# A change to a kernel

A Trainium2 kernel in Tile. Each change is traced through the code before it is run; then its result is given, and at the end why.

## The inputs

From the reference program:

~~~python
D_MODEL = 1024
BATCH = 1
SEQ = 256
DEPTH = 2
GRID_W = 64
CTX_LEN = 256
CHUNK = 128
Q_BLOCK = 128
ROPE_BASE = 10000.0
EPS = 1e-6
BRANCH_DIM = D_MODEL // 2
N_BRANCH = 4
CONV_DIM = BRANCH_DIM
CONV_WIDTH = 31
SSM_INNER = BRANCH_DIM
SSM_HEAD_DIM = 64
SSM_HEADS = SSM_INNER // SSM_HEAD_DIM
SSM_GROUPS = 2
SSM_STATE = 128
SSM_CONV = 5
SSM_XBC = SSM_INNER + 2 * SSM_GROUPS * SSM_STATE
RET_HEADS = 4
RET_QK_DIM = 64
RET_INNER = BRANCH_DIM
RET_V_DIM = RET_INNER // RET_HEADS
MLA_HEADS = 8
MLA_NOPE = 64
MLA_ROPE = 32
MLA_V = BRANCH_DIM // MLA_HEADS
MLA_Q_RANK = 384
MLA_KV_RANK = 256
MLA_INNER = MLA_HEADS * MLA_V
FFN_DIM = ((8 * D_MODEL // 3 + 255) // 256) * 256
IN_SPLITS = (
    2 * CONV_DIM,
    SSM_INNER, SSM_XBC, 2 * SSM_HEADS,
    RET_HEADS * RET_QK_DIM, RET_HEADS * RET_QK_DIM, RET_INNER, RET_INNER,
    MLA_Q_RANK, MLA_KV_RANK, MLA_ROPE,
    N_BRANCH * D_MODEL,
)
N_IN = sum(IN_SPLITS)
kernel_name = 'hybrid_gated_parallel_dit_block'
~~~

The reference program's inputs, by name, type and shape:

~~~text
x: float32 [1, 256, 1024]
c: float32 [1, 1024]
ctx: float32 [1, 256, 1024]
c_ctx: float32 [1024]
w_ada: float32 [2, 1024, 6144]
b_ada: float32 [2, 6144]
norm1_g: float32 [2, 1024]
norm2_g: float32 [2, 1024]
w_in: float32 [2, 1024, 8880]
conv_w: float32 [2, 31, 512]
conv_b: float32 [2, 512]
conv_ln_g: float32 [2, 512]
conv_ln_b: float32 [2, 512]
ssm_conv_w: float32 [2, 5, 1024]
ssm_conv_b: float32 [2, 1024]
ssm_dt_bias: float32 [2, 2, 8]
ssm_a_log: float32 [2, 2, 8]
ssm_d: float32 [2, 8]
ssm_norm_g: float32 [2, 512]
ret_decay: float32 [2, 2, 4]
ret_gn_g: float32 [2, 512]
ret_gn_b: float32 [2, 512]
mla_q_norm_g: float32 [2, 384]
mla_kv_norm_g: float32 [2, 256]
mla_w_uq: float32 [2, 384, 768]
mla_w_ukv: float32 [2, 256, 1024]
w_branch: float32 [2, 4, 512, 1024]
w_out: float32 [2, 1024, 1024]
w_ffn_in: float32 [2, 1024, 5632]
w_ffn_out: float32 [2, 2816, 1024]
final_norm_g: float32 [1024]
~~~

## The kernel

This version passes the check below. Parts that the changes do not touch are left out, as marked.

~~~python
import itertools
from collections import deque
from contextlib import ExitStack
import numpy as np
import concourse.bass as bass
import concourse.tile as tile
from concourse import mybir
from concourse._compat import with_exitstack
F32 = mybir.dt.float32
F32R = mybir.dt.float32r
I32 = mybir.dt.int32
AF = mybir.ActivationFunctionType
ALU = mybir.AluOpType
AX = mybir.AxisListType
D = 1024
KD = D // 128
SEQ = 256
T = 512
L = 2
GRID_W = 64
EPS = 1e-6
CW = 31
FFN = 2816
KF = FFN // 128
ALL = slice(None)
NSLOT = 70
NRAW, NBUF = 6, 3
NLOAD, AHEAD = 3, 2
NMM = 4
FP = ("m", "sr")
MIX = ("smr c", "smr c")
LOOK = (7e3, 3e3)
PACE = (1.4, 1.5)
GATES = (2, 16)
SIZES = (1024, 512, 1024, 16, 256, 256, 512, 512, 384, 256, 32, 4096)
OFF = {}
# ... lines 37 to 40 left out
PCOL = {}
# ... lines 42 to 47 left out
NPAR = _o
CCOL = {}
# ... lines 50 to 54 left out
NCON = _o
def ffn_groups(l):
    return [(0, 11), (11, 22)] if l == 0 else [(0, 22)]
def n_blocks():
    return L * (70 * KD + 18 + 16 + 128 + 64 + 3 * KD * KF + 32) + (L - 1) * (64 + 11 * KD)
NCHUNK = (n_blocks() + 7) // 8
def ar(o, n=128):
    return np.arange(o, o + n)
def heads(first, n, stride, off, size):
    return np.concatenate([stride * h + off + np.arange(size) for h in range(first, first + n)])
class Wide(tuple):
    pass
class Slots:
    def __init__(self, pool, n):
        self.pool, self.free, self.of, self.k = pool, deque(range(n)), {}, 0
        self.half, self.users = {}, {}
    def _slot(self, shape, dtype):
        i = self.free.popleft()
        self.k += 1
        return i, self.pool.tile(shape, dtype, tag=f"s{i}", name=f"u{self.k}", bufs=1)
# ... lines 75 to 91 left out
    def pair(self, n):
        return self([128, n], F32R), self([128, n], F32R)
    def wide(self, n):
        t = self([128, 2 * n], F32R)
        w = Wide((t[:, 0:n], t[:, n:2 * n]))
        w.both = t
        return w
    def put(self, *ts):
        for t in ts:
            t = t.both if isinstance(t, Wide) else t
            if isinstance(t, (tuple, list)):
                self.put(*t)
                continue
            i = self.of.pop(id(t))[0]
            self.users[i] -= 1
            if self.users[i] == 0:
                for d, (j, _) in list(self.half.items()):
                    if j == i:
                        del self.half[d]
                self.free.append(i)
@with_exitstack
def trunk(ctx: ExitStack, tc: tile.TileContext, xin: bass.AP, cin: bass.AP, par: bass.AP, con: bass.AP,
          w_ada: bass.AP, wst: bass.AP, out: bass.AP, wlist: list):
    nc = tc.nc
    V, G = nc.vector, nc.gpsimd
# ... lines 117 to 119 left out
        def activation(o, *a, **k):
            clk["act"] += 130 + 0.85 * width(o)
            nc.scalar.activation(o, *a, **k)
        @staticmethod
        def copy(o, i):
            clk["act"] += 130 + 0.85 * width(o)
            nc.scalar.copy(o, i)
    who = {"now": 0, "last": None}
    class PE:
        @staticmethod
        def _place(i):
            if who["now"]:
                if who["last"] is not None:
                    tc.add_manual_dep(i.ins, who["last"].ins.name,
                                      mybir.DependencyInfo(mybir.DependencyClass.NoSync, mybir.DependencyReason.DATA),
                                      reason="no sooner than its place in the program")
            else:
                who["last"] = i
        @staticmethod
        def matmul(*a, **k):
            PE._place(nc.tensor.matmul(*a, **k))
        @staticmethod
        def transpose(*a, **k):
            PE._place(nc.tensor.transpose(*a, **k))
    PS = bass.MemoryType.PSUM
    cpool = ctx.enter_context(tc.tile_pool(name="const", bufs=1))
    ppool = ctx.enter_context(tc.tile_pool(name="par", bufs=2))
    wpool = ctx.enter_context(tc.tile_pool(name="w", bufs=NBUF))
    upool = ctx.enter_context(tc.tile_pool(name="u", bufs=1))
    small = ctx.enter_context(tc.tile_pool(name="small", bufs=4))
    psm = ctx.enter_context(tc.tile_pool(name="psm", bufs=NMM, space=PS))
    psx = ctx.enter_context(tc.tile_pool(name="psx", bufs=8 - NMM, space=PS))
    U = Slots(upool, NSLOT)
    dpool = ctx.enter_context(tc.tile_pool(name="dram", bufs=1, space=bass.MemoryType.DRAM))
    spill = dpool.tile([128, KD, SEQ], F32, name="spill")
    cnt = [0]
    def nm(s):
        cnt[0] += 1
        return f"{s}_{cnt[0]}"
    def mm():
        return psm.tile([128, 512], F32, tag="mm", name=nm("mm"))
    def mx():
        return psx.tile([128, 512], F32, tag="mx", name=nm("mx"))
    def sm(shape, tag, dtype=F32, bufs=2):
        return small.tile(shape, dtype, tag=tag, name=nm(tag), bufs=bufs)
    def width(o):
        n_ = 1
        for d_ in o.shape[1:]:
            n_ *= d_
        return n_
    def stt(o, i0, s, i1, op0, op1):
        clk["dve"] += 65 + 1.17 * width(o)
        V.scalar_tensor_tensor(out=o, in0=i0, scalar=s, in1=i1, op0=op0, op1=op1)
    def tt(o, i0, i1, op):
        clk["dve"] += 65 + 1.1 * width(o)
        V.tensor_tensor(out=o, in0=i0, in1=i1, op=op)
    def red(o, i, op):
        clk["dve"] += 65 + 1.15 * width(i)
        V.tensor_reduce(out=o, in_=i, axis=AX.X, op=op)
    def ts(o, i0, s1, op0, s2=None, op1=None):
        clk["dve"] += 65 + 0.8 * width(o)
        if op1 is None:
            V.tensor_scalar(out=o, in0=i0, scalar1=s1, scalar2=None, op0=op0)
        else:
            V.tensor_scalar(out=o, in0=i0, scalar1=s1, scalar2=s2, op0=op0, op1=op1)
    MUL, ADD, SUB, MAX = ALU.mult, ALU.add, ALU.subtract, ALU.max
    def split(hi, lo, src, scale=None):
        if scale is None:
            A.copy(hi, src)
            tt(lo, src, hi.bitcast(F32), SUB)
        else:
            A.activation(hi, src, AF.Copy, scale=scale)
            stt(lo, src, scale, hi.bitcast(F32), MUL, SUB)
    def mm3(o, ah, al, bh, bl, start, stop):
        clk["pe"] += 1.26 * width(o)
        PE.matmul(o, ah, bh, start=start, stop=False, skip_group_check=True)
        PE.matmul(o, ah, bl, start=False, stop=False, skip_group_check=True)
        PE.matmul(o, al, bh, start=False, stop=stop, skip_group_check=True)
    clk = {"pe": 0.0, "dve": 0.0, "act": 0.0}
    def mmx(o, a, b, start, stop):
        if len(a) == 2:
            mm3(o, a[0], a[1], b[0], b[1], start, stop)
        else:
            clk["pe"] += 1.68 * width(o)
            PE.matmul(o, a[0], b[0], start=start, stop=stop, skip_group_check=True)
    def mmp(o, c, a, b, start, stop):
        clk["pe"] += 2 * 0.94 * width(b[0])
        for e in range(2):
            r = slice(64 * e, 64 * e + 64)
            PE.matmul(o[r, c], a[:, r], b[e], start=start, stop=stop, tile_position=(0, 64 * e), skip_group_check=True)
    def cut(op, *idx):
        return tuple(t[idx] for t in op)
# ... lines 212 to 233 left out
    c_raw = cpool.tile([128, KD, 2], F32, name="c_raw")
    A.dma_start(c_raw, cin)
    nres = CCOL["delta"][0]
    cons = cpool.tile([128, nres], F32, name="cons")
    A.dma_start(cons[:, 0:128], con[:, 0:128])
    def C(n):
        o, s = CCOL[n]
        return cons[:, o:o + s]
    params = []
    for l in range(L):
        t = cpool.tile([128, NPAR], F32, name=f"par{l}")
# ... lines 245 to 247 left out
    one = cpool.tile([128, 1], F32, name="one")
    G.memset(one, 1.0)
    cs = cpool.tile([128, KD, 32], F32, name="cs")
    G.memset(cs, 0.0)
    pick = cpool.tile([128, 2, 32], F32, name="pick")
# ... lines 253 to 255 left out
    ct = cpool.tile([128, KD, 2], F32, name="ct")
    A.activation(ct, c_raw, AF.Tanh, scale=0.5)
    stt(ct, ct, 1.0, c_raw, ADD, MUL)
    ts(cs[:, :, 0:2], ct, 0.5, MUL)
    W = {"ahead": AHEAD, "pos": 0, "dma": 0, "split": 0, "raw": {}, "hl": {}}
    def w_load(chunk):
        while W["dma"] <= min(chunk, NCHUNK - 1):
            t = wpool.tile([128, 1024], F32, tag="raw", name=nm("raw"), bufs=NRAW)
            nc.sync.dma_start(t, wst[W["dma"]])
            W["raw"][W["dma"]] = t
            W["dma"] += 1
    def w_ensure(chunk):
        while W["split"] <= min(chunk + W["ahead"], NCHUNK - 1):
            c = W["split"]
            w_load(c + NLOAD)
            hi = wpool.tile([128, 1024], F32R, tag="whi", name=nm("whi"))
            lo = wpool.tile([128, 1024], F32R, tag="wlo", name=nm("wlo"))
            with tc.high_priority():
                raw_ = W["raw"].pop(c)
                A.copy(hi, raw_)
                for o_ in (0, 512):
                    tt(lo[:, o_:o_ + 512], raw_[:, o_:o_ + 512], hi[:, o_:o_ + 512].bitcast(F32), SUB)
            W["hl"][c] = (hi, lo)
            W["hl"].pop(c - 8, None)
            W["split"] += 1
    def w_take(blocks, align=1):
        W["pos"] = (W["pos"] + align - 1) // align * align
        pos = W["pos"]
        wlist.append((pos, blocks))
        W["pos"] += len(blocks)
        return pos
    def w_block(b, n=1):
        w_ensure(b // 8)
        hi, lo = W["hl"][b // 8]
        o = (b % 8) * 128
        return hi[:, o:o + 128 * n], lo[:, o:o + 128 * n]
    def linear(arr, nk, cols, X, N, k0=0, c0=0):
        pos = w_take([(arr, k0 + k, cols) for k in range(nk)])
        ps = mm()
        c = slice(c0, c0 + N)
        for k in range(nk):
            wh, wl = w_block(pos + k)
            mm3(ps[:, c], wh, wl, X[k][0][:, c], X[k][1][:, c], k == 0, k == nk - 1)
        return ps
    def linear_wide(arr, nk, cols, X, k0=0):
        pos = w_take([(arr, k0 + k, cols) for k in range(nk)])
        ps = mm()
        clk["pe"] += 1.26 * SEQ * nk
        for k in range(nk):
            wh, wl = w_block(pos + k)
            PE.matmul(ps, wh, X[k].both, start=k == 0, stop=False, skip_group_check=True)
            PE.matmul(ps[:, 0:SEQ], wl, X[k][0], start=False, stop=k == nk - 1, skip_group_check=True)
        return ps[:, 0:SEQ], ps[:, SEQ:2 * SEQ]
    def linears_by_stream(specs, X, n):
# ... lines 310 to 313 left out
        for s in range(n):
            c = slice(s * SEQ, (s + 1) * SEQ)
            for i, ps in enumerate(pss):
                for k in range(KD):
                    wh, wl = w_block(pos[i] + k)
# ... lines 319 to 323 left out
    mods = [ppool.tile([128, 48, 2], F32, tag="mod", name=f"mod{l}") for l in range(L)]
    def ada_finish(l, c0, w, ps):
        sb, n = U([128, w]), w // 128
        A.copy(sb, ps[:, 0:w])
        p2 = mx()
        for b in range(n):
            PE.transpose(p2[:, b * 128:(b + 1) * 128], sb[:, b * 128:(b + 1) * 128], ident)
        U.put(sb)
        o, t0 = PCOL["bada"][0], c0 // 128
        bd = params[l][:, o + t0:o + t0 + 4 * n]
        tt(mods[l][:, t0:t0 + 4 * n, :].rearrange("p (j b) s -> p j b s", j=4),
           p2[:, 0:w].rearrange("p (b j m) -> p j b m", b=n, j=4)[:, :, :, 0:2],
           bd.rearrange("p (j b) -> p j b", j=4).unsqueeze(3).to_broadcast([128, 4, n, 2]), ADD)
    def ada_load(l, c0, w):
        tl = []
        for k in range(KD):
            for o in range(c0, c0 + 4 * w, 512):
                t = U([128, 512])
                nc.sync.dma_start(t, w_ada[l, k * 128:(k + 1) * 128, o:o + 512])
                tl.append(t)
        return tl
    def ada_now(l, c0, w, tl):
        ps, n = mx(), w // 128
        for k in range(KD):
            for j in range(4):
                o = j * w % 512
                PE.matmul(ps[32 * j:32 * j + 32, 0:w], cs[:, k, :], tl[k * n + j * w // 512][:, o:o + w], start=k == 0,
                          stop=k == KD - 1, tile_position=(0, 32 * j), skip_group_check=True)
            U.put(tl[k * n:(k + 1) * n])
        ada_finish(l, c0, w, ps)
    def ada_steps(l, c0, streams):
        w, acc, some = 256, {}, 2 // len(streams)
        for k0 in range(0, KD, some):
            tl = []
            for k in range(k0, k0 + some):
                t = wpool.tile([128, 1024], F32, tag="raw", name=nm("raw"), bufs=NRAW)
                nc.sync.dma_start(t, w_ada[l, k * 128:(k + 1) * 128, c0:c0 + 1024])
                tl.append((k, t))
            yield
            for (k, t), s, h in itertools.product(tl, streams, range(2)):
                th, c = t[:, 512 * h:512 * h + 512], cs[:, k, s:s + 1]
                if k == 0:
                    acc[s, h] = U([128, 512])
                    ts(acc[s, h], th, c, MUL)
                else:
                    stt(acc[s, h], th, c, acc[s, h], MUL, ADD)
        yield
        ps = mx()
        who["now"] += 2
        for i, s in enumerate(streams):
            for j in range(4):
                PE.matmul(ps[32 * j:32 * j + 32, 0:w], pick[:, s, :], acc[s, j // 2][:, j % 2 * w:j % 2 * w + w],
                          start=i == 0, stop=i == len(streams) - 1, tile_position=(0, 32 * j), skip_group_check=True)
        who["now"] -= 2
        for t in acc.values():
            U.put(t)
        ada_finish(l, c0, w, ps)
        yield
    def rsqrt(v, shape):
        y, s, ti = sm(shape, "rs_y"), sm(shape, "rs_s"), sm(shape, "rs_i", I32)
        with tc.high_priority():
            ts(ti, v.bitcast(I32), 1, ALU.logical_shift_right)
            ts(y.bitcast(I32), ti, -1, MUL, 0x5F3759DF, ADD)
            tt(s, y, y, MUL)
            tt(s, s, v, MUL)
# ... lines 389 to 394 left out
    def tok_sums(sums, N):
        nb = N // 128
        p = mx()
        for i, tiles in enumerate(sums):
            for b in range(nb):
                for j, t in enumerate(tiles):
                    PE.matmul(p[:, i * nb + b:i * nb + b + 1], t[:, b * 128:(b + 1) * 128], one, start=j == 0,
                              stop=j == len(tiles) - 1, skip_group_check=True)
        return p[:, 0:len(sums) * nb].rearrange("p (i b) -> p i b", b=nb)
    def rstd_of(sums, N, n, merge=True):
        shape = [128, len(sums), N // 128]
        if merge:
            r = sm(shape, "toks")
            for i, tiles in enumerate(sums):
                if len(tiles) == 2:
                    t = tiles.pop()
# ... lines 411 to 415 left out
                red(r[:, i, :], p[:, :N].rearrange("p (b t) -> p b t", t=128), ADD)
            ts(r, r, 1.0 / n, MUL, EPS, ADD)
            return rsqrt(r, shape)
        r = sm(shape, "toks")
        ts(r, tok_sums(sums, N), 1.0 / n, MUL, EPS, ADD)
        return rsqrt(r, shape)
    def bcast(r, N):
        p = mx()
        for b in range(N // 128):
            PE.transpose(p[:, b * 128:(b + 1) * 128], r[:, b:b + 1].to_broadcast([128, 128]), ident)
        return p
    def sq_add(acc, src, N):
        t = U([128, N])
        A.activation(t[:, :N], src, AF.Square)
        acc = acc or []
        if len(acc) < 2:
            return acc + [t]
        tt(acc[0][:, :N], acc[0][:, :N], acc[1][:, :N], ADD)
        U.put(acc[1])
        return [acc[0], t]
    def stats(acc):
        rs = rstd_of([acc], SEQ, D, False)
        U.put(acc)
        return bcast(rs[:, 0, :], SEQ)
    def modulation(l, gname, ct0):
        o, _ = PCOL[gname]
        a = sm([128, KD, 2], "moda")
        stt(a, mods[l][:, ct0 + 8:ct0 + 16, :], 1.0, params[l][:, o:o + 8].unsqueeze(2).to_broadcast([128, 8, 2]), ADD, MUL)
        return a, mods[l][:, ct0:ct0 + 8, :]
    def norm_apply(hx, src, s, rb, ab):
        c = slice(s * SEQ, (s + 1) * SEQ)
        for k in range(KD):
            y = U([128, SEQ])
            hi, lo = hx[k]
            b = ab[1][:, k, s:s + 1]
            stt(y, src[k][:, c], ab[0][:, k, s:s + 1], rb[:, 0:SEQ], MUL, MUL)
            A.activation(hi[:, c], y, AF.Identity, bias=b)
            stt(lo[:, c], y, b, hi[:, c].bitcast(F32), ADD, SUB)
            U.put(y)
    fill = deque()
    def filler(n=1):
        for _ in range(n):
            while fill:
                try:
                    next(fill[0])
                    break
                except StopIteration:
                    fill.popleft()
    def interleave(lin, others, lookahead):
        gens, done = [lin, *others], set()
# ... lines 466 to 489 left out
    for k in range(KD):
        for s in range(2):
            accs[s] = sq_add(accs[s], xs[k][:, s * SEQ:(s + 1) * SEQ], SEQ)
    rbs = [stats(a_) for a_ in accs]
    tl = ada_load(0, 0, 512)
    w_load(1)
    nc.sync.dma_start(cons[:, 128:], con[:, 128:nres])
    ada_now(0, 0, 512, tl)
    for c0 in range(2048, 6144, 1024):
        fill.append(ada_steps(0, c0, (0, 1)))
    ab = modulation(0, "n1g", 0)
    hx = [U.pair(T) for _ in range(KD)]
# ... lines 502 to 504 left out
    for l in range(L):
        last = l == L - 1
        ns = 1 if last else 2
        N = SEQ * ns
        nb = N // 128
# ... lines 510 to 512 left out
        def P(n, i=0, w=1):
            o, _ = PCOL[n]
            return prm[:, o + i:o + i + w]
        if not last:
            for c0 in range(0, 5120, 1024):
                fill.append(ada_steps(l + 1, c0, (0, 1) if c0 < 2048 else (0,)))
        convw = ppool.tile([128, 4 * CW], F32, tag="convw", name=nm("convw"))
        ts(convw, P("convw", 0, 4 * CW), 0.5, MUL)
        dpar = ppool.tile([128, 24], F32, tag="dpar", name=nm("dpar"))
        ts(dpar[:, 0:4], P("ssmd", 0, 4), 0.5, MUL)
        ts(dpar[:, 4:8], P("ssmg", 0, 4), 0.5, MUL)
        ts(dpar[:, 8:12], P("lnb", 0, 4), 0.5, MUL)
        na = ppool.tile([128, 16], F32, tag="na", name=nm("na"))
        A.activation(na, P("alog", 0, 16), AF.Exp)
        ts(na, na, -1.0, MUL)
        lg = ppool.tile([128, 4, 8], F32, tag="lg", name=nm("lg"))
        A.activation(lg[:, 0, :], P("rdec", 0, 8), AF.Exp)
        ts(lg[:, 1, :], lg[:, 0, :], -256.0, MUL)
        ts(lg[:, 2, :], lg[:, 0, :], -1.0, MUL)
        br, R, E = {}, {}, {}
        def win(name, i, n, cols=None):
            return linear(("w_in", l), KD, ar(OFF[name] + 128 * i) if cols is None else cols, hx, n)
        def silu2(ps_, n):
            t_ = U([128, n])
            with tc.high_priority():
                A.activation(t_[:, :n], ps_[:, :n], AF.Tanh, scale=0.5)
                stt(t_[:, :n], t_[:, :n], 1.0, ps_[:, :n], ADD, MUL)
            return t_
        def taps(dst, src, n, w0, nt, b):
            s_ = n // SEQ
            dv, sv = (t_[:, :n].rearrange("p (s t) -> p s t", s=s_) for t_ in (dst, src))
            h_ = nt // 2
            ts(dst[:, :n], src[:, :n], w0(h_), MUL, b, ADD)
            yield
            for d in [x for m in range(1, h_ + 1) for x in (m, -m)]:
                a_, b_ = max(0, -d), SEQ - max(0, d)
                stt(dv[:, :, a_:b_], sv[:, :, a_ + d:b_ + d], w0(h_ + d), dv[:, :, a_:b_], MUL, ADD)
                yield
        def lin():
# ... lines 552 to 554 left out
            def zs():
                for i in range(4):
                    R["z", i] = silu2(win("z", i, N), N)
                    yield f"+z{i}"
# ... lines 559 to 578 left out
            for name, nt, n, gn in (("ckv", 2, T, "kvng"), ("cq", 3, N, "qng")):
                a_ = None
                for i in range(nt):
                    ps = win(name, i, n)
                    t = U([128, n])
                    with tc.high_priority():
                        A.copy(t[:, :n], ps[:, :n])
                    a_ = sq_add(a_, t[:, :n], n)
                    R[name, i] = t
                    yield None
                R[name] = rank_norm(name, nt, n, gn, a_)
                yield f"+{name}"
            if not last:
# ... lines 592 to 616 left out
            for b in range(4):
                m, t = sm([128, 4], "vmean"), U([128, 512])
                pvv = pv[b].rearrange("p (h v) -> p h v", h=4)
                red(m, pvv, ADD)
                ts(m, m, 1.0 / 128, MUL)
                tt(t.rearrange("p (h v) -> p h v", h=4), pvv, m.unsqueeze(2).to_broadcast([128, 4, 128]), SUB)
                R["rv", b] = operand(fr, t, [128, 512])
            yield "+rv"
            mg = [None] * 8
            for h in range(4):
                R["rg", h] = silu2(win("rg", h, N), N)
                yield f"+rg{h}"
            order = (1, 3, 2, 0)
            gates, todo = deque(), deque((i, f) for i in order for f in range(8))
            def gate(ahead):
                while todo and len(gates) < ahead:
                    i_, f_ = todo.popleft()
                    pg = win("gate", 8 * i_ + f_, N)
                    t_ = U([128, N])
                    A.activation(t_[:, :N], pg[:, :N], AF.Tanh, scale=0.5)
                    gates.append(t_)
                    yield
            yield from gate(GATES[l])
            for n, i in enumerate(order):
                yield f"br{i}"
                bx = []
                for t in br[i]:
                    hi, lo = U.pair(N)
                    split(hi[:, :N], lo[:, :N], t[:, :N], 0.5 if i in (0, 2) else None)
                    U.put(t)
                    bx.append((hi, lo))
                for f in range(8):
                    yield from gate(GATES[l] + 1 if n < 3 else len(todo))
                    t = gates.popleft()
                    pb = linear(("w_branch", l, i), 4, ar(128 * f), bx, N)
                    with tc.high_priority():
                        stt(t[:, :N], t[:, :N], 1.0, pb[:, :N], ADD, MUL)
                        if n == 0:
                            mg[f] = t
                        else:
                            tt(mg[f][:, :N], mg[f][:, :N], t[:, :N], ADD)
                            U.put(t)
                    if n == 3:
                        t = mg[f]
                        if f == 7:
                            U.put(hx)
                        hi, lo = U.pair(N)
                        split(hi[:, :N], lo[:, :N], t[:, :N], 0.5)
                        U.put(t)
                        mg[f] = (hi, lo)
                    filler()
                    yield None
                U.put(bx)
            R["mo"] = mg
        def ssm():
            yield "misc"
            misc = R["misc"]
            p = mx()
            for b in range(4):
                PE.transpose(p[:, b * 16:(b + 1) * 16], misc[0:16, b * 128:(b + 1) * 128], ident[0:16, 0:16])
            tmp = U([128, 8, 4, 16])
            z, e, q, s2, la = (tmp[:, i] for i in range(5))
            cum, dt = tmp[:, 5:8], sm([128, 4, 16], "dt", bufs=1)
            tt(z, p[:, 0:64].rearrange("p (b h) -> p b h", b=4), P("dtb", 0, 16).unsqueeze(1).to_broadcast([128, 4, 16]), ADD)
            stt(e, z, -1.0, z, MUL, MAX)
            A.activation(e, e, AF.Exp, scale=-1.0)
            ts(q, e, 2.0, ADD)
            V.reciprocal(q, q)
            tt(e, e, q, MUL)
            tt(s2, e, e, MUL)
            ts(q, s2, 1.0 / 17, MUL)
            for d in (15, 13, 11, 9, 7, 5, 3):
                stt(q, q, 1.0 / d, s2, ADD, MUL)
            stt(e, q, 1.0, e, ADD, MUL)
            ts(z, z, 0.0, MAX)
            stt(dt, e, 2.0, z, MUL, ADD)
            tt(la, dt, na.unsqueeze(1).to_broadcast([128, 4, 16]), MUL)
            p = mx()
            for i, mname in enumerate(("triu", "tril", "ones")):
                PE.matmul(p[:, 64 * i:64 * i + 64], C(mname), la.rearrange("p b h -> p (b h)"), start=True, stop=True,
                          skip_group_check=True)
            A.copy(cum, p[:, 0:192].rearrange("p (i b h) -> p i b h", i=3, b=4))
            lc, std, nlc, st = (sm([128, 4, 16], n_, bufs=1) for n_ in ("lc", "std", "nlc", "st"))
            ld = sm([128, 4, 16], "ld", bufs=1)
            ts(ld, dt, 1e-37, MAX)
            A.activation(ld, ld, AF.Ln)
            V.tensor_copy(lc[:, :, 0:8], cum[:, 0, :, 0:8])
            V.tensor_copy(lc[:, :, 8:16], cum[:, 1, :, 8:16])
            tt(st[:, :, 0:8], cum[:, 1, :, 0:8], la[:, :, 0:8], SUB)
            tt(st[:, :, 8:16], cum[:, 0, :, 8:16], la[:, :, 8:16], SUB)
            tot = cum[:, 2]
            ts(nlc, lc, -1.0, MUL)
            tt(std, ld, st, ADD)
            ac, eq = (sm([128, 2, 16], n_, bufs=1) for n_ in ("ac", "eq"))
            V.tensor_copy(ac, std[:, 2:4, :])
            tt(ac[:, 0, 0:8], std[:, 2, 0:8], tot[:, 3, 0:8], ADD)
            tt(ac[:, 1, 8:16], std[:, 3, 8:16], tot[:, 2, 8:16], ADD)
            V.tensor_copy(eq, lc[:, 0:2, :])
            tt(eq[:, 1, 0:8], lc[:, 1, 0:8], tot[:, 0, 0:8], ADD)
            tt(eq[:, 0, 8:16], lc[:, 0, 8:16], tot[:, 1, 8:16], ADD)
            p, p2 = mx(), mx()
            for b in range(nb):
                PE.transpose(p[0:16, b * 128:(b + 1) * 128], lc[:, b, :], ident)
            for b in range(2):
                PE.transpose(p2[0:16, b * 128:(b + 1) * 128], eq[:, b, :], ident)
            U.put(tmp)
            r1, r2 = U([16, N]), U([16, 256])
            A.copy(r1[:, :N], p[0:16, :N])
            A.copy(r2, p2[0:16, :SEQ])
            drow = dpool.tile([16, 768], F32, tag="drow", name=nm("drow"))
            A.dma_start(drow[:, 0:N], r1[:, :N])
            A.dma_start(drow[:, 512:768], r2)
            U.put(r1, r2)
            yield
            Y, accs = [], []
            for g in range(2):
                u, xt = {}, {}
                for c in (2 * g, 2 * g + 1, 4 + g, 6 + g):
                    yield f"xbc{c}"
                    n = N if c >= 6 else T
                    y, t = U([128, n]), U([128, n])
                    for _ in taps(y, R["xbc", c], n, lambda j: P("scw", c * 5 + j), 5, P("scb", c)):
                        pass
                    U.put(R.pop(("xbc", c)))
                    A.activation(t[:, :n], y[:, :n], AF.Tanh, scale=0.5)
                    stt(y[:, :n], t[:, :n], 1.0, y[:, :n], ADD, MUL)
                    U.put(t)
                    if c < 4:
                        u[c] = y
                        p = mx()
                        for b in range(4):
                            PE.transpose(p[:, b * 128:(b + 1) * 128], y[:, b * 128:(b + 1) * 128], ident)
                        xt[c] = operand(True, p, [128, 512], 0.5)[0]
                    elif c < 6:
                        bo = operand(fs, y, [128, n])
                    else:
                        co = operand(fs, y, [128, n])
                    yield
                gt = []
                for kst, qst in ((0, 0), (1, 0), (1, 1))[:1 + ns]:
                    p = mx()
                    for kb in range(2):
                        ks = slice((2 * kst + kb) * 128, (2 * kst + kb + 1) * 128)
                        qs = slice(qst * SEQ, (qst + 1) * SEQ)
                        mmx(p[:, kb * SEQ:(kb + 1) * SEQ], cut(bo, ALL, ks), cut(co, ALL, qs), True, True)
                    t = U([128, 512])
                    A.activation(t, p, AF.Copy, scale=0.25)
                    gt.append(t)
                U.put(bo, co)
                gxx, gcx = gt[0], gt[1]
                gcc = gt[2] if ns == 2 else None
                for hh in range(4):
                    h = 4 * g + hh
                    pr = h // 2
                    if h % 2 == 0:
                        we = []
                    pf, pb, pq = U([128, N]), U([128, N]), U([128, 2, 256])
                    A.dma_start(pf[:, :N], drow[h, 0:N].partition_broadcast(128))
                    A.dma_start(pb[:, :N], drow[8 + h, 0:N].partition_broadcast(128))
                    A.dma_start(pq, drow[h:16:8, 512:768].partition_broadcast(128))
                    ws = []
                    for s in range(ns):
                        c0 = s * SEQ
                        k0, k1 = 2 * s, 2 * s + 1
                        a_, t, w = U([128, 4, 128]), U([128, 2, 128]), U([128, 512])
                        w4 = w.rearrange("p (a b) -> p a b", a=4)
                        l0, l1 = slice(c0, c0 + 128), slice(c0 + 128, c0 + 256)
                        ts(a_[:, 0], pf[:, l0], nlc[:, k0, h:h + 1], ADD, ld[:, k0, h:h + 1], ADD)
                        ts(a_[:, 3], pf[:, l1], nlc[:, k1, h:h + 1], ADD, ld[:, k1, h:h + 1], ADD)
                        ts(a_[:, 2], pb[:, l0], nlc[:, k0, 8 + h:9 + h], ADD, ld[:, k0, 8 + h:9 + h], ADD)
                        ts(a_[:, 1], pb[:, l1], nlc[:, k1, 8 + h:9 + h], ADD, ld[:, k1, 8 + h:9 + h], ADD)
                        G.affine_select(out=a_[:, 0:4:3], in_=a_[:, 0:4:3], pattern=[[0, 2], [1, 128]],
                                        compare_op=ALU.is_ge, fill=-1e5, base=0, channel_multiplier=-1)
                        G.affine_select(out=a_[:, 1:3], in_=a_[:, 1:3], pattern=[[0, 2], [-1, 128]],
                                        compare_op=ALU.is_ge, fill=-1e5, base=0, channel_multiplier=1)
                        A.activation(w4[:, 1], pf[:, l1], AF.Exp, bias=std[:, k0, h:h + 1])
                        A.activation(w4[:, 2], pb[:, l0], AF.Exp, bias=std[:, k1, 8 + h:9 + h])
                        A.activation(w4[:, 0:4:3], a_[:, 0:2], AF.Exp)
                        A.activation(t, a_[:, 2:4], AF.Exp)
                        tt(w4[:, 0:4:3], w4[:, 0:4:3], t, ADD)
                        U.put(a_, t)
                        tt(w, w, gxx if s == 0 else gcc, MUL)
                        ws.append(w)
                    w, t = U([128, 512]), U([128, 512])
                    for j in range(2):
                        js = slice(j * SEQ, (j + 1) * SEQ)
                        A.activation(w[:, js], pq[:, 0], AF.Exp, bias=ac[:, j, h:h + 1])
                        A.activation(t[:, js], pq[:, 1], AF.Exp, bias=ac[:, j, 8 + h:9 + h])
                    U.put(pf, pb, pq)
                    tt(w, w, t, ADD)
                    U.put(t)
                    tt(w, w, gcx, MUL)
                    we.append((ws, w))
                    yield
                    if h % 2 == 0:
                        continue
                    py = mx()
                    for s in range(ns):
                        parts = [(2 * s + j, [w_[0][s] for w_ in we], j) for j in range(2)]
                        if s == 0:
                            parts += [(2 + j, [w_[1] for w_ in we], j) for j in range(2)]
                        for i, (kb, wo, j) in enumerate(parts):
                            js = slice(j * SEQ, (j + 1) * SEQ)
                            mmp(py, slice(s * SEQ, (s + 1) * SEQ), xt[pr][:, kb * 128:(kb + 1) * 128],
                                [w_[:, js] for w_ in wo], i == 0, i == len(parts) - 1)
                    U.put(*we)
                    Y.append(U([128, N]))
                    stt(Y[-1][:, :N], u[pr][:, :N], dpar[:, pr:pr + 1], py[:, :N], MUL, ADD)
                    U.put(u[pr], xt[pr])
                    yield
                U.put(gt)
                a_ = None
                for i in (2 * g, 2 * g + 1):
                    yield f"z{i}"
                    zz = R.pop(("z", i))
                    tt(Y[i][:, :N], Y[i][:, :N], zz[:, :N], MUL)
                    U.put(zz)
                    a_ = sq_add(a_, Y[i][:, :N], N)
                accs.append(a_)
            rs = rstd_of(accs, N, 4 * 256)
            U.put(accs)
            for g in range(2):
                rb = bcast(rs[:, g, :], N)
                for i in (2 * g, 2 * g + 1):
                    stt(Y[i][:, :N], Y[i][:, :N], dpar[:, 4 + i:5 + i], rb[:, :N], MUL, MUL)
            br[1] = Y
            yield "+br1"
        def rope(X, perm, cname, sname):
            p_ = mx()
            PE.matmul(p_[:, :SEQ], C(perm), X[:, :SEQ], start=True, stop=True)
            t_ = U([128, SEQ])
            tt(t_[:, :SEQ], p_[:, :SEQ], C(sname), MUL)
            tt(X[:, :SEQ], X[:, :SEQ], C(cname), MUL)
            tt(X[:, :SEQ], X[:, :SEQ], t_[:, :SEQ], ADD)
            U.put(t_)
        def ret():
            rk, rq = [], []
            for name, n, lst in (("rk", T, rk), ("rq", N, rq)):
                for i in range(2):
                    yield f"{name}{i}"
                    X = R.pop((name, i))
                    rope(X, "perma", "cosr", "sinr")
                    lst.append(operand(fr, X, [128, n]))
            dl, adl = U([128, 384]), U([128, 384])
            for t, n_ in ((dl, "delta"), (adl, "adelta")):
                A.dma_start(t, con[:, CCOL[n_][0]:CCOL[n_][0] + 384])
            yield "rv"
            ys, sq = [], []
            for h in range(4):
                r = slice(64 * (h % 2), 64 * (h % 2) + 64)
                qo, ko = rq[h // 2], rk[h // 2]
                sm_, sc_, t1, t2 = (U([128, 384]) for _ in range(4))
                nf, nbk = lg[:, 2, h:h + 1], lg[:, 2, 4 + h:5 + h]
                A.activation(sm_, adl, AF.Exp, scale=nf)
                A.activation(t1, adl, AF.Exp, scale=nbk)
                G.affine_select(out=sm_, in_=sm_, pattern=[[1, 384]], compare_op=ALU.is_ge, fill=0.0, base=-128,
                                channel_multiplier=-1)
                G.affine_select(out=t1, in_=t1, pattern=[[-1, 384]], compare_op=ALU.is_ge, fill=0.0, base=128,
                                channel_multiplier=1)
                tt(sm_, sm_, t1, ADD)
                A.activation(sc_, dl, AF.Exp, scale=nf, bias=lg[:, 1, h:h + 1])
                A.activation(t2, dl, AF.Exp, scale=lg[:, 0, 4 + h:5 + h], bias=lg[:, 1, 4 + h:5 + h])
                tt(sc_, sc_, t2, ADD)
                U.put(t1, t2)
                wt = []
                p = mx()
                for kb in range(2):
                    ks = slice(kb * 128, (kb + 1) * 128)
                    mmx(p[:, kb * SEQ:(kb + 1) * SEQ], cut(ko, r, ks), cut(qo, r, slice(0, SEQ)), True, True)
# ... lines 886 to 889 left out
                for kb, o in ((2, 128), (3, 0)):
# ... lines 891 to 894 left out
                    stt(w[:, 0:SEQ], p[:, 0:SEQ], 0.125, sc_[:, o:o + SEQ], MUL, MUL)
                    if ns == 2:
                        stt(w[:, SEQ:N], p[:, SEQ:N], 0.125, sm_[:, o:o + SEQ], MUL, MUL)
                    wt.append(operand(fr, w, [128, N]))
# ... lines 899 to 926 left out
            yield "+br2"
        def rank_norm(name, nt, n, gname, a_):
            rs_ = rstd_of([a_], n, 128 * nt)
            U.put(a_)
            rb_ = bcast(rs_[:, 0, :], n)
            res_ = []
            for i in range(nt):
                t_ = R.pop((name, i))
                hi_, lo_ = U.pair(n)
                stt(t_[:, :n], t_[:, :n], P(gname, i), rb_[:, :n], MUL, MUL)
                split(hi_[:, :n], lo_[:, :n], t_[:, :n])
                U.put(t_)
                res_.append((hi_, lo_))
            return res_
        def mla():
# ... lines 942 to 965 left out
            def softmax(p, n):
                m, sm1, pe = sm([128, n], f"smx{n}"), sm([128, n], f"sms{n}"), U([128, 512])
                V.tensor_reduce(out=m, in_=p.rearrange("p (b t) -> p b t", b=n), axis=AX.X, op=MAX, negate=True)
                clk["dve"] += 65 + 1.15 * width(p)
                for b in range(n):
                    c_ = slice(b * 512 // n, (b + 1) * 512 // n)
                    A.activation(pe[:, c_], p[:, c_], AF.Exp, bias=m[:, b:b + 1], accum_out=sm1[:, b:b + 1])
                V.reciprocal(sm1, sm1)
                for b in range(n):
                    c_ = slice(b * 512 // n, (b + 1) * 512 // n)
                    A.activation(pe[:, c_], pe[:, c_], AF.Copy, scale=sm1[:, b:b + 1])
                return pe
            def first(kt, qt):
                px = []
                for lb in range(2):
# ... lines 981 to 983 left out
                    px.append(softmax(p, 1))
                if ns == 2:
                    p = mx()
                    for lb in range(2):
# ... lines 988 to 992 left out
            def second(px):
                pt = []
                for srcs in ([(px[0], 0), (px[1], 0)], [(px[0], 256), (px[1], 256)],
                             [(px[-1], 0), (px[-1], 256)])[:1 + ns]:
                    p = mx()
                    for k2 in range(2):
                        for lb, (t_, o) in enumerate(srcs):
                            PE.transpose(p[:, k2 * SEQ + lb * 128:k2 * SEQ + (lb + 1) * 128],
                                         t_[:, o + k2 * 128:o + (k2 + 1) * 128], ident)
                    pt.append(operand(True, p, [128, 512])[0])
                U.put(px)
                return pt
            def third(pr, pts):
                vs = slice(pr * 128, (pr + 1) * 128)
                py = mx()
                for kb in range(4):
                    js = slice((kb % 2) * SEQ, (kb % 2 + 1) * SEQ)
                    mmp(py, slice(0, SEQ), va[kb][:, vs], [t_[kb // 2][:, js] for t_ in pts], kb == 0, kb == 3)
                if ns == 2:
                    for k2 in range(2):
                        js = slice(k2 * SEQ, (k2 + 1) * SEQ)
                        mmp(py, slice(SEQ, T), va[2 + k2][:, vs], [t_[2][:, js] for t_ in pts], k2 == 0, k2 == 1)
                U.put(pts)
                outs.append(U([128, N]))
                A.copy(outs[-1][:, :N], py[:, :N])
            for rt in range(2):
                ps = linear(("mla_w_uq", l), 3, heads(4 * rt, 4, 96, 64, 32), cq, N)
                X = U([128, N])
                A.copy(X[:, :N], ps[:, :N])
                rope(X, "permb", "cosm", "sinm")
                for pr in (2 * rt, 2 * rt + 1):
                    psk = linear(("mla_w_ukv", l), 2, heads(2 * pr, 2, 128, 0, 64), ckv, T)
                    kk = []
                    for e_ in range(2):
# ... lines 1027 to 1030 left out
                        else:
                            split(ko[0][0:64, :], ko[1][0:64, :], rows)
                        for t_, s_ in zip(ko, kr):
                            (A if fm else G).dma_start(t_[64:96, :], s_[64:96, :])
                        kk.append(ko)
                    psq = linear(("mla_w_uq", l), 3, heads(2 * pr, 2, 96, 0, 64), cq, N)
# ... lines 1037 to 1061 left out
        def conv():
# ... lines 1063 to 1065 left out
            for i in (0, 2):
                yield f"gated{i + 1}"
                gens = [taps(hs[i + e_], R["gated", i + e_], N,
                             lambda j, o=(i + e_) * CW: convw[:, o + j:o + j + 1], CW, P("convb", i + e_))
                        for e_ in range(2)]
                for n_, _ in enumerate(zip(*gens)):
                    if n_ % 2:
                        yield
                U.put(R.pop(("gated", i)), R.pop(("gated", i + 1)))
            t = U([128, N])
            tt(t[:, :N], hs[0][:, :N], hs[1][:, :N], ADD)
            for i in (2, 3):
                tt(t[:, :N], t[:, :N], hs[i][:, :N], ADD)
            m = sm([128, 1, nb], "mean")
            ts(m, tok_sums([[t]], N), 1.0 / 512, MUL)
            U.put(t)
            mb = bcast(m[:, 0, :], N)
            a_ = None
            for i in range(4):
                tt(hs[i][:, :N], hs[i][:, :N], mb[:, :N], SUB)
                a_ = sq_add(a_, hs[i][:, :N], N)
            yield
            rs = rstd_of([a_], N, 512)
            U.put(a_)
            rb = bcast(rs[:, 0, :], N)
            for i in range(4):
                t = U([128, N])
                y = hs[i][:, :N]
                stt(y, y, P("lng", i), rb[:, :N], MUL, MUL)
                A.activation(t[:, :N], y, AF.Tanh, scale=0.5, bias=dpar[:, 8 + i:9 + i])
                A.activation(y, y, AF.Identity, bias=P("lnb", i))
                stt(y, t[:, :N], 1.0, y, ADD, MUL)
                U.put(t)
            br[0] = hs
            yield "+br0"
        def chain(*gens):
            for g in gens:
                yield from g()
# ... lines 1104 to 1112 left out
        def residual(f, ps_, ct0, s):
            c_ = slice(s * SEQ, (s + 1) * SEQ)
            with tc.high_priority():
                stt(xs[f][:, c_], ps_[:, c_], mod[:, ct0 + f, s:s + 1], xs[f][:, c_], MUL, ADD)
            return xs[f][:, c_]
        def out_by_stream(arr, X, nk, k0, ct0, norm):
            nx = None
            tl_ = ada_load(l, 5 * D, 256) if last and norm is not None else None
            for s in range(ns):
                acc_ = None
                for f in range(8):
                    ps_ = (linear_wide(arr, nk, ar(128 * f), X, k0) if isinstance(X[0], Wide) else
                           linear(arr, nk, ar(128 * f), X, SEQ, k0, s * SEQ))
                    if isinstance(X[0], Wide):
                        residual(f, ps_[1], ct0, s)
# ... lines 1128 to 1146 left out
        for a, b in grp:
            act = []
            def whole(halves_):
                t_ = U([128, SEQ])
                with tc.high_priority():
                    A.copy(t_, halves_[1])
                    tt(t_, t_, halves_[0], ADD)
                return t_
            def swi(pa, pg):
                if last:
                    pa, pg = whole(pa), whole(pg)
                t_, two = silu2(pg, N), U.wide(N) if last else U.pair(N)
                hi_, lo_ = two
                tt(t_[:, :N], t_[:, :N], pa[:, :N], MUL)
                if last:
                    U.put(pa, pg)
                split(hi_[:, :N], lo_[:, :N], t_[:, :N], 0.5)
                U.put(t_)
                act.append(two)
                filler()
            fin = ("w_ffn_in", l)
            j = a
            if a == 0 and ns == 2:
                pa0, pg0, pa1 = linears_by_stream([(fin, ar(0)), (fin, ar(FFN)), (fin, ar(128))], hx, 2)
                swi(pa0, pg0)
# ... lines 1172 to 1179 left out
            if b < KF:
                for f in range(8):
                    ps = linear(("w_ffn_out", l), b - a, ar(128 * f), act, N, a)
                    for s in range(ns):
                        residual(f, ps, 40, s)
                    filler()
            else:
                U.put(hx)
                while fill and not last:
                    filler()
                r = out_by_stream(("w_ffn_out", l), act, b - a, a, 40, None if last else (l + 1, "n1g", 0))
# ... lines 1191 to 1200 left out
        o, _ = PCOL["fing"]
        A.activation(xs[k][:, 0:SEQ], xs[k][:, 0:SEQ], AF.Copy, scale=params[0][:, o + k:o + k + 1])
    for b in range(2):
        for h in range(2):
# ... lines 1205 to 1209 left out
            else:
                ts(y, p, rs[:, 0, b:b + 1], MUL)
            nc.sync.dma_start(out[b * 128:(b + 1) * 128, h * 512:(h + 1) * 512], y)
    assert W["pos"] <= 8 * NCHUNK
def _tiles(a):
    return np.ascontiguousarray(a.reshape(-1, 128).T)
def _constants():
    c = np.zeros((128, NCON), np.float32)
    def put(n, v):
        o, s = CCOL[n]
        c[:, o:o + s] = v
# ... lines 1221 to 1233 left out
    for suf, rot in (("r", 64), ("m", 32)):
        rows = SEQ // GRID_W
        row = np.repeat(np.arange(rows, dtype=np.float32), GRID_W)
        col = np.tile(np.arange(GRID_W, dtype=np.float32), rows)
# ... lines 1238 to 1249 left out
        def put(n, v):
            o, s = PCOL[n]
            p[l][:, o:o + s] = v
# ... lines 1253 to 1272 left out
def _stream(inp, wlist):
    w = np.zeros((NCHUNK, 128, 8, 128), np.float32)
    for pos, blocks in wlist:
        for i, (arr, k, cols) in enumerate(blocks):
            a = inp[arr[0]]
            for j in arr[1:]:
# ... lines 1279 to 1287 left out
def kernel(**inputs):
# ... lines 1289 to 1301 left out
    args = [nc.dram_tensor(n, getattr(a, "shape", a), F32, kind="ExternalInput").ap() for n, a in arrays.items()]
    args.append(nc.dram_tensor("y_out", (SEQ, D), F32, kind="ExternalOutput").ap())
# ... lines 1304 to 1310 left out
~~~

## The check

Each version is built for the chip and then run in the instruction-level simulator with its race detector on. The run must end, and the outputs must be finite and agree with the reference within bounds. A version can fail by a data race, a semaphore race, a deadlock, NaN or inf, wrong values, a read of memory that it has not written, or a refusal by the build. The simulator fills memory that was never written with NaN and refuses most reads of bytes that still belong to an earlier tile. Tile gives a tile its slot at its first write; tiles of one tag take their slots in the order in which the code first writes them, while other ready work may be reordered; a deadlock over slots is found when the kernel is built.

## Change 1, to the kernel above

~~~diff
--- before.py
+++ after.py
@@ -696,7 +696,7 @@
                 PE.matmul(p[:, 64 * i:64 * i + 64], C(mname), la.rearrange("p b h -> p (b h)"), start=True, stop=True,
                           skip_group_check=True)
             A.copy(cum, p[:, 0:192].rearrange("p (i b h) -> p i b h", i=3, b=4))
-            lc, std, nlc, st = (sm([128, 4, 16], n_, bufs=1) for n_ in ("lc", "std", "nlc", "st"))
+            lc, std, nld, st = (sm([128, 4, 16], n_, bufs=1) for n_ in ("lc", "std", "nld", "st"))
             ld = sm([128, 4, 16], "ld", bufs=1)
             ts(ld, dt, 1e-37, MAX)
             A.activation(ld, ld, AF.Ln)
@@ -705,7 +705,7 @@
             tt(st[:, :, 0:8], cum[:, 1, :, 0:8], la[:, :, 0:8], SUB)
             tt(st[:, :, 8:16], cum[:, 0, :, 8:16], la[:, :, 8:16], SUB)
             tot = cum[:, 2]
-            ts(nlc, lc, -1.0, MUL)
+            tt(nld, ld, lc, SUB)
             tt(std, ld, st, ADD)
             ac, eq = (sm([128, 2, 16], n_, bufs=1) for n_ in ("ac", "eq"))
             V.tensor_copy(ac, std[:, 2:4, :])
@@ -770,39 +770,39 @@
                     pr = h // 2
                     if h % 2 == 0:
                         we = []
-                    pf, pb, pq = U([128, N]), U([128, N]), U([128, 2, 256])
-                    A.dma_start(pf[:, :N], drow[h, 0:N].partition_broadcast(128))
-                    A.dma_start(pb[:, :N], drow[8 + h, 0:N].partition_broadcast(128))
+                    pq = U([128, 2, 256])
+                    rows_ = [U([128, 512]) for _ in range(ns)]
+                    for s, pp in enumerate(rows_):
+                        A.dma_start(pp.rearrange("p (d t) -> p d t", d=2),
+                                    drow[h:16:8, s * SEQ:(s + 1) * SEQ].partition_broadcast(128))
                     A.dma_start(pq, drow[h:16:8, 512:768].partition_broadcast(128))
                     ws = []
-                    for s in range(ns):
-                        c0 = s * SEQ
+                    for s, pp in enumerate(rows_):
                         k0, k1 = 2 * s, 2 * s + 1
                         a_, t, w = U([128, 4, 128]), U([128, 2, 128]), U([128, 512])
-                        w4 = w.rearrange("p (a b) -> p a b", a=4)
-                        l0, l1 = slice(c0, c0 + 128), slice(c0 + 128, c0 + 256)
-                        ts(a_[:, 0], pf[:, l0], nlc[:, k0, h:h + 1], ADD, ld[:, k0, h:h + 1], ADD)
-                        ts(a_[:, 3], pf[:, l1], nlc[:, k1, h:h + 1], ADD, ld[:, k1, h:h + 1], ADD)
-                        ts(a_[:, 2], pb[:, l0], nlc[:, k0, 8 + h:9 + h], ADD, ld[:, k0, 8 + h:9 + h], ADD)
-                        ts(a_[:, 1], pb[:, l1], nlc[:, k1, 8 + h:9 + h], ADD, ld[:, k1, 8 + h:9 + h], ADD)
-                        G.affine_select(out=a_[:, 0:4:3], in_=a_[:, 0:4:3], pattern=[[0, 2], [1, 128]],
+                        w4, p4 = (t_.rearrange("p (a b) -> p a b", a=4) for t_ in (w, pp))
+                        tt(a_.rearrange("p (d k) t -> p d k t", d=2), pp.rearrange("p (d k t) -> p d k t", d=2, k=2),
+                           nld[:, k0:k0 + 2, h:16:8].rearrange("p k d -> p d k").unsqueeze(3)
+                           .to_broadcast([128, 2, 2, 128]), ADD)
+                        G.affine_select(out=a_[:, 0:2], in_=a_[:, 0:2], pattern=[[0, 2], [1, 128]],
                                         compare_op=ALU.is_ge, fill=-1e5, base=0, channel_multiplier=-1)
-                        G.affine_select(out=a_[:, 1:3], in_=a_[:, 1:3], pattern=[[0, 2], [-1, 128]],
+                        G.affine_select(out=a_[:, 2:4], in_=a_[:, 2:4], pattern=[[0, 2], [-1, 128]],
                                         compare_op=ALU.is_ge, fill=-1e5, base=0, channel_multiplier=1)
-                        A.activation(w4[:, 1], pf[:, l1], AF.Exp, bias=std[:, k0, h:h + 1])
-                        A.activation(w4[:, 2], pb[:, l0], AF.Exp, bias=std[:, k1, 8 + h:9 + h])
+                        A.activation(w4[:, 1], p4[:, 1], AF.Exp, bias=std[:, k0, h:h + 1])
+                        A.activation(w4[:, 2], p4[:, 2], AF.Exp, bias=std[:, k1, 8 + h:9 + h])
                         A.activation(w4[:, 0:4:3], a_[:, 0:2], AF.Exp)
                         A.activation(t, a_[:, 2:4], AF.Exp)
                         tt(w4[:, 0:4:3], w4[:, 0:4:3], t, ADD)
                         U.put(a_, t)
                         tt(w, w, gxx if s == 0 else gcc, MUL)
                         ws.append(w)
+                    U.put(rows_)
                     w, t = U([128, 512]), U([128, 512])
                     for j in range(2):
                         js = slice(j * SEQ, (j + 1) * SEQ)
                         A.activation(w[:, js], pq[:, 0], AF.Exp, bias=ac[:, j, h:h + 1])
                         A.activation(t[:, js], pq[:, 1], AF.Exp, bias=ac[:, j, 8 + h:9 + h])
-                    U.put(pf, pb, pq)
+                    U.put(pq)
                     tt(w, w, t, ADD)
                     U.put(t)
                     tt(w, w, gcx, MUL)
~~~

### Trace

1. Diff, hunk by hunk.
 - Hunk 1: pool `small` loses tag "nlc" and gains "nld", shape [128, 4, 16] F32, bufs=1.
 - Hunk 2: `ts(nlc, lc, -1.0, MUL)` becomes `tt(nld, ld, lc, SUB)` on the vector engine.
 - Hunk 3a: `pf`, `pb` of [128, N] give way to `rows_`, a list of `ns` tiles [128, 512]. Each is filled by one DMA from `drow[h:16:8, s * SEQ:(s + 1) * SEQ]`. `pq` is now taken first.
 - Hunk 3b: four `ts` into `a_` become one `tt` over a 4-D view, with `nld` broadcast.
 - Hunk 3c: the two `affine_select` calls take `a_[:, 0:2]` and `a_[:, 2:4]` instead of `0:4:3` and `1:3`.
 - Hunk 3d: two Exp activations read `p4[:, 1]` and `p4[:, 2]`.
 - Hunk 3e: `U.put(rows_)` follows the s loop; the later put frees only `pq`.
 - No PSUM bank and no hand-written semaphore is touched.

2. Are `ld` and `lc` both written when `nld` is formed? `ts(ld, dt, 1e-37, MAX)` and the Ln activation write all of `ld`. The copies into `lc[:, :, 0:8]` and `lc[:, :, 8:16]` cover all 16 columns. All of them precede the `tt` in program order, and Tile tracks the cross-engine read after write. `nld` therefore holds ld − lc in all 64 columns. No printed line of `ssm` still names `nlc`, `pf`, `pb`, `l0`, `l1` or `c0` of the old loop. The tag swap keeps 256 bytes, so space does not grow there.

3. Does the DMA land the rows in the order that the views assume? For h = 0, `h:16:8` selects rows 0 and 8; for h = 5, rows 5 and 13; for h = 7, rows 7 and 15. That is two rows each time. The source after `partition_broadcast(128)` is [128, 2, 256], and the destination `pp.rearrange("p (d t) -> p d t", d=2)` is [128, 2, 256]. Forward occupies elements 0–255 and backward 256–511, so all 512 elements are written. The destination keeps partitions in dim 0, and the later dims stay within the row, as the Trainium skill's SBUF page requires.

4. Are the read columns of `drow` written? `A.dma_start(drow[:, 0:N], r1[:, :N])` writes columns 0 to N−1. With ns = 2, N = 512, and s = 1 reads 256–511. With ns = 1, N = 256, and only s = 0 reads 0–255. `r1` comes from transposes of `lc` for b in range(nb), on all 16 rows. The read stays inside the written part for both layers, and Tile orders a DRAM tile's reads after its write.

5. What lands in each block of `a_`? The output view "p (d k) t" makes index 2d + k. The input view of `pp`, "p (d k t)", puts block (d, k) at offset 256d + 128k, matching one direction's query block k. The scalar view `nld[:, k0:k0 + 2, h:16:8]` is [128, 2, 2] as (k, d). The rearrange makes it (d, k), and `unsqueeze(3)` with `to_broadcast([128, 2, 2, 128])` spreads it along t.
 - s = 0, h = 5: a_0 = fwd query block 0 + nld[0, 5]; a_1 = fwd block 1 + nld[1, 5]; a_2 = bwd block 0 + nld[0, 13]; a_3 = bwd block 1 + nld[1, 13].
 - s = 1: k0 = 2, so the indices become 2 and 3, both within the four blocks.
 Before, a_0 and a_2 held the same contents, but a_1 was bwd block 1 and a_3 fwd block 1. Blocks 1 and 3 have changed places, so every later reader must agree.

6. Do the masks follow that swap? The forward one, base 0 and multiplier −1 with pattern [1, 128], keeps t ≥ p; it now covers a_0 and a_1, both forward. The backward one keeps p ≥ t; it covers a_2 and a_3, both backward. Each view is [128, 2, 128], matching a pattern of counts 2 and 128. The mask still precedes the Exp, so no large positive exponent gets through on the excluded side.

7. Do the Exps and the sum pair correctly? `A.activation(w4[:, 0:4:3], a_[:, 0:2], AF.Exp)` puts a_0 in w4_0 and a_1 (fwd, block 1) in w4_3. `t` takes a_2 and a_3, both backward. `tt(w4[:, 0:4:3], w4[:, 0:4:3], t, ADD)` gives w4_0 = fwd + bwd of block 0 and w4_3 = fwd + bwd of block 1. The old code added the same two terms in w4_3 in the other order. Addition is commutative, so the swap is harmless.

8. The off-diagonal blocks: `p4` splits `pp` into 0 = fwd block 0, 1 = fwd block 1, 2 = bwd block 0, 3 = bwd block 1. `w4[:, 1]` needs forward at query block 1 with key block 0: it reads p4_1 with bias `std[:, k0, h:h + 1]`. `w4[:, 2]` needs backward at query block 0 with key block 1: p4_2 with `std[:, k1, 8 + h:9 + h]`. Both equal the old `pf[:, l1]` and `pb[:, l0]`. All four blocks of `w` are written before `tt(w, w, gxx ...)`.

9. Does the new association cost accuracy? Old: (pf − lc) + ld. New: pf + (ld − lc). The difference ld − lc is now rounded at the size of lc, about 6e-8 of it; for a cumulative decay in the hundreds that is near 1e-5 in the exponent. `std` and `ac` already sum terms of similar size. The relative change in weights is small, though the check's bound is not printed.

10. Operand legality of the new `tt`: all three are F32 in SBUF, with matching [128, 2, 2, 128] views. The free dims of the broadcast are d step 8, k step 16, t step 0: three dims. The Trainium skill's scalar-operand page gives this instruction three 3-D patterns. `ada_finish` shows a three-free-dim operand whose dims do not merge, j step 32, b step 128, m step 1, so the partition dim is not one of the three. Both inputs are full 128-partition tiles, so their start quadrants do not differ.

11. Slots. For ns = 2, old `pf` and `pb` were two [128, 512] tiles; `rows_` is two. For ns = 1, two [128, 256] tiles become one [128, 512]: the same bytes. Does `U.put(rows_)` unwrap a list? Yes: `isinstance(t, (tuple, list))` calls `self.put(*t)`. It sits after the last read of any `pp`; the following activations read only `pq` and `ac` and write `w` and `t`. Any reuse of such a slot comes later in program order, and Tile's release waits on all accessors. The slots are returned earlier than before, so the peak in this body does not rise. The half-slot code of `Slots` is left out.

12. Pacing. `clk["dve"]` per s goes from 4·(65 + 102.4), about 670, to 65 + 563, about 628. `interleave` is left out, so its use of the clock cannot be followed. A 6 percent shift alters interleaving slightly, and the yields and their slot holdings stay where they were.

13. Python names: the generator expression for `w4, p4` is unpacked at once, with `(w, pp)` evaluated in the body. `rows_` uses `ns` and `U` from enclosing scope. `t_` does not leak over `t`. Nothing unresolved remains.

14. Weighing: no fault was found. The riskiest new access is the broadcast `nld` operand together with the reordered `a_` blocks. It is closed by the "p k d -> p d k" view and by masks over 0:2 and 2:4. The small remaining doubt is the builder's handling of that view and the unseen pacing. The forecast is that the version passes.

Verdict before the run: it passes the check (chance of passing: 92 in 100).

### Result

The version passed the check. It also gave the right result on a Trainium2 chip.

## Why change 1 passed

A near version produced NaN or inf:

~~~text
NonfiniteError: dt.float32@u110_914_set:[[512, 128], [1, 128]]_acted has 4650 nonfinite elements, 28.38134765625%
~~~

From that version to this one (the hunks that bear on the fault; one other is left out):

~~~diff
--- before.py
+++ after.py
@@ -771,29 +771,31 @@
                     if h % 2 == 0:
                         we = []
-                    pf, pb, pq = U([128, N]), U([128, N]), U([128, 2, 256])
-                    A.dma_start(pf[:, :N], drow[h, 0:N].partition_broadcast(128))
-                    A.dma_start(pb[:, :N], drow[8 + h, 0:N].partition_broadcast(128))
+                    pq = U([128, 2, 256])
+                    rows_ = [U([128, 512]) for _ in range(ns)]
+                    for s, pp in enumerate(rows_):
+                        A.dma_start(pp.rearrange("p (d t) -> p d t", d=2),
+                                    drow[h:16:8, s * SEQ:(s + 1) * SEQ].partition_broadcast(128))
                     A.dma_start(pq, drow[h:16:8, 512:768].partition_broadcast(128))
                     ws = []
-                    for s in range(ns):
-                        c0 = s * SEQ
+                    for s, pp in enumerate(rows_):
                         k0, k1 = 2 * s, 2 * s + 1
-                        t, w = U([128, 2, 128]), U([128, 512])
-                        w4 = w.rearrange("p (a b) -> p a b", a=4)
-                        l0, l1 = slice(c0, c0 + 128), slice(c0 + 128, c0 + 256)
-                        A.activation(w4[:, 0], pf[:, l0], AF.Exp, bias=nld[:, k0, h:h + 1])
-                        A.activation(w4[:, 3], pf[:, l1], AF.Exp, bias=nld[:, k1, h:h + 1])
-                        G.affine_select(out=w4[:, 0:4:3], in_=w4[:, 0:4:3], pattern=[[0, 2], [1, 128]],
-                                        compare_op=ALU.is_ge, fill=0.0, base=0, channel_multiplier=-1)
-                        A.activation(t[:, 0], pb[:, l0], AF.Exp, bias=nld[:, k0, 8 + h:9 + h])
-                        A.activation(t[:, 1], pb[:, l1], AF.Exp, bias=nld[:, k1, 8 + h:9 + h])
-                        G.affine_select(out=t, in_=t, pattern=[[0, 2], [-1, 128]],
-                                        compare_op=ALU.is_ge, fill=0.0, base=0, channel_multiplier=1)
-                        A.activation(w4[:, 1], pf[:, l1], AF.Exp, bias=std[:, k0, h:h + 1])
-                        A.activation(w4[:, 2], pb[:, l0], AF.Exp, bias=std[:, k1, 8 + h:9 + h])
+                        a_, t, w = U([128, 4, 128]), U([128, 2, 128]), U([128, 512])
+                        w4, p4 = (t_.rearrange("p (a b) -> p a b", a=4) for t_ in (w, pp))
+                        tt(a_.rearrange("p (d k) t -> p d k t", d=2), pp.rearrange("p (d k t) -> p d k t", d=2, k=2),
+                           nld[:, k0:k0 + 2, h:16:8].rearrange("p k d -> p d k").unsqueeze(3)
+                           .to_broadcast([128, 2, 2, 128]), ADD)
+                        G.affine_select(out=a_[:, 0:2], in_=a_[:, 0:2], pattern=[[0, 2], [1, 128]],
+                                        compare_op=ALU.is_ge, fill=-1e5, base=0, channel_multiplier=-1)
+                        G.affine_select(out=a_[:, 2:4], in_=a_[:, 2:4], pattern=[[0, 2], [-1, 128]],
+                                        compare_op=ALU.is_ge, fill=-1e5, base=0, channel_multiplier=1)
+                        A.activation(w4[:, 1], p4[:, 1], AF.Exp, bias=std[:, k0, h:h + 1])
+                        A.activation(w4[:, 2], p4[:, 2], AF.Exp, bias=std[:, k1, 8 + h:9 + h])
+                        A.activation(w4[:, 0:4:3], a_[:, 0:2], AF.Exp)
+                        A.activation(t, a_[:, 2:4], AF.Exp)
                         tt(w4[:, 0:4:3], w4[:, 0:4:3], t, ADD)
-                        U.put(t)
+                        U.put(a_, t)
                         tt(w, w, gxx if s == 0 else gcc, MUL)
                         ws.append(w)
+                    U.put(rows_)
                     w, t = U([128, 512]), U([128, 512])
                     for j in range(2):
~~~

The weak place is the exponent on the masked side. For a forward block the argument is lc at the query, plus ld − lc at the key. With a decaying `lc` it grows positive where the key comes after the query. The fp32 Exp then overflows to inf.

The code decides it: `tt(...)` forms the sums in `a_`, `G.affine_select(... fill=-1e5 ...)` replaces the excluded side, and only then do `A.activation(w4[:, 0:4:3], a_[:, 0:2], AF.Exp)` and its partner for `t` run. The excluded exponents become −1e5 and give 0. The masks over `0:2` and `2:4` fit the (d, k) order of `nld` and of the row view.

The near version ran `A.activation(w4[:, 0], pf[:, l0], AF.Exp, ...)` and its three companions on unmasked exponents, and selected with `fill=0.0` only after each pair. Its message reports 4650 nonfinite elements, 28.38% of 128 × 128, in an `_acted` output with row step 512. That shape fits one block of the 512-wide `w`, likely `w4[:, 0]` or `w4[:, 3]`; the message does not name the instruction. One triangle off the diagonal holds 8128 cells, so 4650 fits overflow in part of it. The later select would overwrite those cells, but the checker stops at the write.

The trace in hindsight. Step 6 decided it: the mask "still precedes the Exp, so no large positive exponent gets through", which is exactly what the near version gave up. Step 9's size for `lc` was a guess, and steps 11 and 12 stopped at left-out code of `Slots` and `interleave`. The pass settles, for the simulator, the rounding against the unprinted bound, the slots and the pacing, and shows that the builder takes the broadcast `nld` view. The separate chip result confirms the values there.

To carry over. When masked exponentials are regrouped and the excluded exponents can overflow, check that the fill still lands on the exponent before the Exp, and that each mask's slice follows the new block order; a select after the Exp then comes too late, since the checker stops at the overflowed result.
